# A change to a kernel

A Trainium2 kernel in Tile. Each change is traced through the code before it is run; then its result is given, and at the end why.

## The inputs

From the reference program:

~~~python
D_MODEL = 1024
BATCH = 1
SEQ = 256
DEPTH = 2
N_EVEN = (DEPTH + 1) // 2
N_ODD = DEPTH // 2
N_NORMS = 6
D_FF = ((8 * D_MODEL // 3 + 127) // 128) * 128
FFN_RES = 0.5
SB_HEADS = 8
SB_HEAD_DIM = 64
SB_WIDTH = SB_HEADS * SB_HEAD_DIM
SB_BLOCK = 128
CONV_CH = D_MODEL // 2
CONV_WIDTH = 31
EVEN_IN = 3 * SB_WIDTH + 2 * CONV_CH
EVEN_OUT = SB_WIDTH + CONV_CH
GLA_HEADS = 4
GLA_KEY = D_MODEL // 2
GLA_VAL = D_MODEL
GLA_DK = GLA_KEY // GLA_HEADS
GLA_DV = GLA_VAL // GLA_HEADS
GATE_RANK = 16
GATE_TAU = 16.0
GLA_CHUNK = 64
ODD_IN = 2 * GLA_KEY + 2 * GLA_VAL + GATE_RANK
NORM_EPS = 1e-6
DEPTH_2 = 1
N_HEADS_A = 8
HEAD_DIM_A = 64
ROT_DIM = HEAD_DIM_A // 4
ROPE_THETA = 500000.0
N_HEADS_IDX = 8
HEAD_DIM_IDX = 64
TOPK_MAX = 256
Q_BLOCK = 128
N_HEADS_R = 4
HEAD_DIM_RK = 128
HEAD_DIM_RV = 256
RET_CHUNK = 128
RET_THETA = 10000.0
D_FF_2 = 2816
NEG = -1e30
D_IN = sum(SPLIT_SIZES)
_drawn_inputs = setup_inputs
def setup_inputs(seed=0):
    out = dict(first_inputs(seed))
    for name, value in second_inputs(seed + 1).items():
        if name != "x":
            out[name + "_2"] = value
    return out
def setup_inputs(seed=0):
    import zlib
    import numpy as np
    out = dict(_drawn_inputs(seed))
    spreads = {}
    factors = {'conv_ln_b': 3.476,
     'gla_b_gate': 8.0,
     'b_ada_2': 8.0,
     'norm1_w_2': 8.0,
     'gn_w_2': 8.0,
     'norm2_w_2': 8.0,
     'final_norm_w_2': 2.85}
    for name, (base, spread) in spreads.items():
        noise = np.random.default_rng([zlib.crc32(name.encode()), seed]).standard_normal(out[name].shape)
        drawn = base * np.exp(spread * noise) if base else spread * noise
        out[name] = __import__('jax').numpy.asarray(drawn.astype(out[name].dtype))
    for name, factor in factors.items():
        out[name] = (out[name] * factor).astype(out[name].dtype)
    return out
~~~

## The kernel

This version passes the check below. Parts that the changes do not touch are left out, as marked.

~~~python
from contextlib import ExitStack
import numpy as np
import concourse.bass as bass
import concourse.tile as tile
from concourse import mybir
from concourse._compat import with_exitstack
F32 = mybir.dt.float32
F32R = mybir.dt.float32r
U8 = mybir.dt.uint8
I32 = mybir.dt.int32
AF = mybir.ActivationFunctionType
ALU = mybir.AluOpType
AX = mybir.AxisListType.X
S = 256
D = 1024
FF = 2816
NJ = FF // 256
EPS = 1e-6
NEG = -1e30
CW = 31
WCH = 1024
NRAW = 4
NS4 = 28
NS2 = 16
NH = 3
TB = (5, 6)
KO = (0, 4, 1, 5, 2, 6, 3, 7)
TD, TP, TC = (3, 2), 3, ((5, 6), (5, 6), (4, 6), (4, 5))
PRE = (1, 1, 2)
PRT = (0, 0, 2)
PRF = (0, 0, 2)
CT, CS = (2, 2), (0, 1)
CU = (2, 0, 1, 2)
DEPTH = (14, (10, 9), (10, 10), (10, 10))
NT = 2
LO, CL = ((1, 0), (1, 1)), 1
PG = 5
SV = 3
NA = 3
LC = (1, 2, 1, 2, 2, 2, 2, 2)
NW = 8
KS = (1, 3, 5, 7)
TE = (2, 0, 4, 4)
MAGIC = 0x5f3759df
W2 = dict(qa=0, ka=512, va=1024, iq=1536, ik=2048, iw=2112, qr=2120, kr=2632,
          vr=3144, gr=4168, ga=5192, gb=6216)
def constants():
    c = {}
    i = np.arange(128)
    c["c_ntri"] = -(i[:, None] >= i[None, :]).astype(np.float32)
    zm = np.zeros((128, 384), np.float32)
    zm[:, :128] = np.where(i[:, None] < i[None, :], 0.0, NEG)
    zm[:, 256:] = zm[:, :128]
    c["c_zmask"] = zm
    c["c_causal"] = np.where(i[None, :] <= i[:, None], 0.0, NEG).astype(np.float32)
    sel = np.zeros((128, 8, 128), np.float32)
    t = i[None, :]
    j = i[:, None]
    for l in range(7):
        n = 64 >> l
        up = (t // n) % 2 == 1
        s = j
        sel[:, 1 + l] = ((s // (2 * n) == t // (2 * n)) & ((s // n) % 2 == 0) & up).astype(np.float32)
    sel[:, 0] = (i[:, None] == i[None, :]).astype(np.float32)
    lev = np.stack([np.stack([(j <= t) & (j // 64 == t // 64)] * 2, 1), np.stack([j > t, j <= t], 1)], 2)
    c["c_lev"] = lev.reshape(128, 2, 256).astype(np.float32) / np.float32(16.0)
    c["c_sel"] = sel
    c["c_fold"] = (i[:, None] % 32 == i[None, :] % 32).astype(np.float32)
    pos = np.arange(S, dtype=np.float32)
    inv = (1.0 / (np.float32(500000.0) ** (np.arange(0, 16, 2, dtype=np.float32) / np.float32(16)))).astype(np.float32)
    ang = (pos[:, None] * inv[None, :]).astype(np.float32)
    cos, sin = np.cos(ang).astype(np.float32).T, np.sin(ang).astype(np.float32).T
    rc = np.ones((128, S), np.float32)
    rs = np.zeros((128, S), np.float32)
    for b in (0, 64):
        rc[b:b + 8] = cos
        rc[b + 8:b + 16] = cos
        rs[b:b + 8] = -sin
        rs[b + 8:b + 16] = sin
    c["c_rope"] = np.stack([rc, rs], 1)
    inv = (1.0 / (np.float32(10000.0) ** (np.arange(0, 128, 2, dtype=np.float32) / np.float32(128)))).astype(np.float32)
    ang = (pos[:, None] * inv[None, :]).astype(np.float32)
    cos, sin = np.cos(ang).astype(np.float32).T, np.sin(ang).astype(np.float32).T
    c["c_rot"] = np.stack([np.tile(cos, (2, 1)), np.tile(sin, (2, 1))], 1)
    lg = np.log(np.float32(1.0) - np.float32(2.0) ** (-5.0 - np.arange(4, dtype=np.float32))).astype(np.float32)
    dec = np.zeros((128, 4, 384), np.float32)
    diff = (t - j).astype(np.float32)
    for h in range(4):
        a = np.where(diff >= 0, np.exp(lg[h] * np.maximum(diff, 0)), 0.0)
        dec[:, h, :128] = a
        dec[:, h, 256:] = a
        dec[:, h, 128:256] = np.exp(lg[h] * (127.0 - j)) * np.exp(lg[h] * (t + 1.0))
    c["c_dec"] = (dec * np.float32(128 ** -0.5)).astype(np.float32)
    return {k: np.ascontiguousarray(v, dtype=np.float32) for k, v in c.items()}
def weight_plan(a):
    plan = []
    def cols(name, w, c0, n, k0=0, nk=8):
        plan.append((name, w[k0 * 128:(k0 + nk) * 128, c0:c0 + n].rearrange("(k p) c -> p k c", p=128), nk, n))
    def tall(name, w, c0):
        for k0 in (0, 4):
            cols(name, w, c0, 256, k0, 4)
    def wide(name, w, c0=0, n=1024, nk=8):
        for cc in range(c0, c0 + n, 512):
            for k0 in range(0, nk, 2):
                cols(name, w, cc, 512, k0, 2)
    def tail(name, w):
        for k0 in range(0, 8, 2):
            for cc in (0, 512):
                cols(name, w, cc, 512, k0, 2)
    def ffn(wa, wb, b0, wo):
        for j in range(NJ + 1):
            if j == 0:
                for k0 in (0, 4):
                    cols("fa", wa, 0, 256, k0, 4)
                    cols("fb", wb, b0, 256, k0, 4)
            elif j < NJ:
                tall("fa", wa, j * 256)
                tall("fb", wb, b0 + j * 256)
            for i in range(2 if 0 < j <= NJ - NH else 2 * NH if j == NJ else 0):
                cols("fo", wo, 0, 1024, 2 * (min(j - 1, NJ - NH)) + i, 1)
    w1, w1o, w2, w2o = a["ffn1_w_in"], a["ffn1_w_out"], a["ffn2_w_in"], a["ffn2_w_out"]
    ffn(w1[0], w1[0], FF, w1o[0])
    hw = a["hyb_w_in"][0]
    wide("hv", hw, 1024, 512)
    for c in range(2):
        tall("hu", hw, 1536 + 256 * c)
        tall("hg", hw, 2048 + 256 * c)
    for c in range(2):
        tall("hq", hw, 256 * c)
# ... lines 130 to 165 left out
    def __init__(self, xh, xl):
        self.h, self.l = xh, xl
        self.r = None
        self.rb = None
@with_exitstack
def block_kernel(ctx: ExitStack, tc: tile.TileContext, a: dict, out: bass.AP, upto: int = 99):
    nc = tc.nc
    pe, act, dve, pool = nc.tensor, nc.scalar, nc.vector, nc.gpsimd
    const = ctx.enter_context(tc.tile_pool(name="const", bufs=1))
    raws = ctx.enter_context(tc.tile_pool(name="raws", bufs=NRAW))
    sm = ctx.enter_context(tc.tile_pool(name="sm", bufs=4))
    wk = ctx.enter_context(tc.tile_pool(name="wk", bufs=1))
    ps = ctx.enter_context(tc.tile_pool(name="ps", bufs=8, space=bass.MemoryType.PSUM))
    ctx.enter_context(tc.manual_schedule())
    def pb():
        return ps.tile([128, 512], F32, tag="pb", name="pb")
    def pp():
        return [pb(), pb()]
    def x8(shape, dt=F32R, name="x8"):
        return wk.tile(shape, dt, tag="x8", name=name, bufs=4)
    def s4(shape, dt=F32, name="s4"):
        return wk.tile(shape, dt, tag="s4", name=name, bufs=NS4)
    def s2(shape, dt=F32, name="s2"):
        return wk.tile(shape, dt, tag="s2", name=name, bufs=NS2)
    plan = weight_plan(a)
    raw_t, cv_t = {}, {}
    pos = {"dma": 0, "cv": 0, "use": 0, "depth": DEPTH[0]}
    side = []
    def feed_dma(n):
        while pos["dma"] < min(n, len(plan)):
            i = pos["dma"]
            _, src, nk, n_ = plan[i]
            r = raws.tile([128, WCH], F32, tag="raw", name="raw")
            nc.sync.dma_start(r[:, :nk * n_].rearrange("p (k c) -> p k c", k=nk), src)
            raw_t[i] = r
            pos["dma"] += 1
    def feed_cv(n, lo_on=dve):
        while pos["cv"] < min(n, len(plan)):
            i = pos["cv"]
            feed_dma(i + NRAW)
            _, _, nk, n_ = plan[i]
            r = raw_t.pop(i)[:, :nk * n_]
            hi = s4([128, WCH], F32R, name="hi")
            lo = s4([128, WCH], F32R, name="lo")
            hv, lv = hi[:, :nk * n_], lo[:, :nk * n_]
            if plan[i][0] in ("rq", "rk"):
                r = r.rearrange("p (k h u f) -> p k h u f", k=nk, h=2, u=2)
                hv, lv = (z.rearrange("p (k u h f) -> p k h u f", k=nk, h=2, u=2) for z in (hv, lv))
                parts = [(hv[:, :, :, u], lv[:, :, :, u], r[:, :, :, u]) for u in range(2)]
            else:
                parts = [(hv, lv, r)]
            for hv, lv, r in parts:
                act.activation(hv, r, AF.Copy)
                lo_on.tensor_tensor(lv, r, hv, op=ALU.subtract)
            cv_t[i] = tuple(z[:, :nk * n_].rearrange("p (k c) -> p k c", k=nk) for z in (hi, lo))
            pos["cv"] += 1
    def nxt(*names, ahead=True):
        i = pos["use"]
        for d_, nm in enumerate(names):
            assert plan[i + d_][0] == nm, (plan[i + d_][0], nm)
        n = i + len(names)
        feed_cv(max(n, min(i - 1 + pos["depth"], pos["cv"] + len(names) + 1)) if ahead else n)
        pos["use"] += len(names)
        for _ in names:
            for f in list(side):
                f()
        r = [cv_t.pop(i + d_) for d_ in range(len(names))]
        return r if len(r) > 1 else r[0]
    def catch_up(n, lo_on=dve):
        feed_cv(min(pos["use"] - 1 + pos["depth"], pos["cv"] + n), lo_on)
    def mm3(o, lh, ll, rh, rl, start, stop):
        pe.matmul(o, lh, rh, start=start, stop=False)
        pe.matmul(o, lh, rl, start=False, stop=False)
        pe.matmul(o, ll, rh, start=False, stop=stop)
    def tsl(t):
        return slice(t * 128, (t + 1) * 128)
    rows = const.tile([128, 3, 128], F32, name="rows")
    cols_ = const.tile([128, 3, 128], F32, name="cols")
    ident = const.tile([128, 128], F32, name="ident")
    ones = const.tile([128, 128], F32, name="ones")
    h = const.tile([128, 2, D], F32, name="h")
    nc.sync.dma_start(h[:, 0], a["x"][0, 0:128, :])
    act.dma_start(rows[0:96, 0, :], a["norm_g"].rearrange("l n (k p) -> (l n k) p", p=128))
    act.preload_act_table_set("silu_and_others")
    feed_dma(4)
    nc.sync.dma_start(h[:, 1], a["x"][0, 128:256, :])
    dve.memset(rows[:, 1:], 0.0)
    pool.memset(ident, 1.0)
    pool.affine_select(ident, ident, pattern=[[-1, 128]], compare_op=ALU.is_equal, fill=0.0, base=0,
                       channel_multiplier=1)
    dve.memset(ones, 1.0)
    eps = const.tile([128, 1], F32, name="eps")
    dve.memset(eps, EPS)
    def row_load(b, r0, src):
        pool.dma_start(rows[r0:r0 + src.shape[0], b, :], src)
    def col_load(b, n):
        p0 = pb()
        pe.transpose(p0[:, :n], rows[:n, b, :], ident[:n, :n])
        dve.tensor_copy(cols_[:, b, :n], p0[:, :n])
    def late_rows():
        row_load(2, 0, a["norm1_w_2"].rearrange("(k p) -> k p", p=128))
        row_load(2, 8, a["norm2_w_2"].rearrange("(k p) -> k p", p=128))
        row_load(2, 16, a["c_2"].rearrange("o (k p) -> (o k) p", p=128))
        row_load(2, 24, a["conv_dw_b"].rearrange("o (k p) -> (o k) p", p=128))
        row_load(2, 28, a["conv_ln_g"].rearrange("o (k p) -> (o k) p", p=128))
        row_load(2, 32, a["conv_ln_b"].rearrange("o (k p) -> (o k) p", p=128))
        row_load(2, 36, a["b_ada_2"].rearrange("(k p) -> k p", p=128))
        row_load(1, 0, a["conv_dw_w"][0].rearrange("w (k p) -> (w k) p", p=128))
    def gcol(l, n):
        c0 = (l * 6 + n) * 8
        return cols_[:, 0, c0:c0 + 8]
    def brow(src):
        t = s4([128, D], name="brow")
        pool.dma_start(t, bass.AP(tensor=src.tensor, offset=src.offset, ap=[[0, 128], [1, D]]))
        return t
    def rsqrt1(eng, ss, m, neps):
        v = sm.tile([128, 1], F32, tag="rs_v", name="rs_v")
        vh = sm.tile([128, 1], F32, tag="rs_h", name="rs_h")
        y = sm.tile([128, 1], F32, tag="rs_y", name="rs_y")
        t = sm.tile([128, 1], F32, tag="rs_t", name="rs_t")
        eng.tensor_scalar(v, ss[:, 0:1], ss[:, 1:2], neps, op0=ALU.add, op1=ALU.add)
        eng.tensor_scalar(y.bitcast(I32), v.bitcast(I32), -0.5, float(MAGIC + (m << 23)), op0=ALU.mult, op1=ALU.add)
        if eng is dve:
            dve.tensor_scalar(vh, v, 0.5 * 4.0 ** -m, None, op0=ALU.mult)
            for _ in range(3):
                dve.scalar_tensor_tensor(t, in0=y, scalar=vh, in1=y, op0=ALU.mult, op1=ALU.mult)
                dve.scalar_tensor_tensor(y, in0=t, scalar=1.5, in1=y, op0=ALU.subtract, op1=ALU.mult, reverse0=True)
        else:
            pool.tensor_scalar(vh, v, -0.5 * 4.0 ** -m, None, op0=ALU.mult)
            for _ in range(3):
                pool.tensor_tensor(t, y, y, op=ALU.mult)
                pool.tensor_scalar(t, t, vh, 1.5, op0=ALU.mult, op1=ALU.add)
                pool.tensor_tensor(y, y, t, op=ALU.mult)
        return y
    def rsqrtn(v, n, big=False):
        mk = (lambda nm: s2([128, n], name=nm)) if big else (lambda nm: sm.tile([128, n], F32, tag=nm, name=nm))
        y, t = mk("rn_y"), mk("rn_t")
        dve.tensor_scalar(y.bitcast(I32), v.bitcast(I32), -0.5, float(MAGIC), op0=ALU.mult, op1=ALU.add)
        for _ in range(3):
            dve.scalar_tensor_tensor(t, in0=y, scalar=0.5, in1=y, op0=ALU.mult, op1=ALU.mult)
            dve.tensor_tensor(t, t, v, op=ALU.mult)
            dve.scalar_tensor_tensor(y, in0=t, scalar=1.5, in1=y, op0=ALU.subtract, op1=ALU.mult, reverse0=True)
        return y
    def sumsq1(ss, i, src, scale=1.0):
        sq = s2([128, 512], name="sq")
        act.activation(sq, src, AF.Square, scale=scale, accum_out=ss[:, i:i + 1])
    def sumsq(src2):
        ss = sm.tile([128, 2], F32, tag="ss", name="ss")
        for i in range(2):
            sumsq1(ss, i, src2[i])
        return ss
    def add_normed(t, f, gb, m, rin=None):
        tm = [s2([128, 512], name="tm") for _ in range(2)]
        def gain(i):
            g_ = gb[:, i * 512:(i + 1) * 512]
            if rin is None:
                dve.tensor_tensor(tm[i], f[i], g_, op=ALU.mult)
            else:
                dve.scalar_tensor_tensor(tm[i], in0=f[i], scalar=rin, in1=g_, op0=ALU.mult, op1=ALU.mult)
        def add(i):
            hv = h[:, t, i * 512:(i + 1) * 512]
            dve.scalar_tensor_tensor(hv, in0=tm[i], scalar=r, in1=hv, op0=ALU.mult, op1=ALU.add)
        ss = sm.tile([128, 2], F32, tag="ss", name="ss")
        sc1 = 1.0 if rin is None else rin
        sumsq1(ss, 0, f[0], sc1)
        gain(0)
        yield
        sumsq1(ss, 1, f[1], sc1)
        r = rsqrt1(dve, ss, m, D * EPS)
        add(0)
        gain(1)
        add(1)
    def add_gated(t, f, g):
        for i in range(2):
            hv = h[:, t, i * 512:(i + 1) * 512]
            tm = s2([128, 512], name="tm")
            dve.tensor_tensor(tm, f[i], g[:, i * 512:(i + 1) * 512], op=ALU.mult)
            dve.tensor_tensor(hv, hv, tm, op=ALU.add)
            if i == 0:
                yield
    def h_trans(nz, t, halves):
        if 0 in halves:
            nz.p = pp()
        for i in halves:
            for k in range(4):
                c0 = i * 512 + k * 128
                pe.transpose(nz.p[i][:, k * 128:(k + 1) * 128], h[:, t, c0:c0 + 128], ident)
    class Lazy:
        early = False
        def __init__(self, g):
            self.g = g
            self.x = Norm(x8([128, 8, S], name="xh"), x8([128, 8, S], name="xl"))
            self.x.r = [None, None]
        def trans(self, t, halves=(0, 1)):
            h_trans(self, t, halves)
        def spread(self, t=0):
            pass
        def evac(self, t):
            for k in KO:
                self.evac1(t, k)
        def evac1(self, t, k):
                x, sl = self.x, tsl(t)
                pk = self.p[k // 4][:, (k % 4) * 128:(k % 4 + 1) * 128]
                gk = self.g[:, k:k + 1]
                act.activation(x.h[:, k, sl], pk, AF.Copy, scale=gk)
                dve.scalar_tensor_tensor(x.l[:, k, sl], in0=pk, scalar=gk, in1=x.h[:, k, sl],
                                         op0=ALU.mult, op1=ALU.subtract)
        def scale(self, t):
            ss = sumsq([h[:, t, :512], h[:, t, 512:]])
            self.x.r[t] = rsqrt1(pool, ss, 5, D * EPS)
        def rows(self):
            p = pb()
            for t in range(2):
                dg = s2([128, 128], name="dg")
                act.activation(dg, ident, AF.Copy, scale=self.x.r[t])
                pe.matmul(p[:, tsl(t)], ones, dg, start=True, stop=True)
            self.x.rb = s2([128, S], name="rb")
            dve.tensor_copy(self.x.rb, p[:, :S])
    class Shifted:
        early = True
        def __init__(self, g, shift, fill):
            self.g, self.sh, self.fill = g, shift, fill
            self.x = Norm(x8([128, 8, S], name="xh"), x8([128, 8, S], name="xl"))
        def trans(self, t, halves=(0, 1)):
            h_trans(self, t, halves)
            if 1 not in halves:
                return
            r = rsqrt1(dve, sumsq([h[:, t, :512], h[:, t, 512:]]), 5, D * EPS)
            self.pg = [s2([128, 4, 128], name="pg") for _ in range(2)]
            for k in range(8):
                if k == PG:
                    self.dg = s2([128, 128], name="dg")
                    act.activation(self.dg, ident, AF.Copy, scale=r)
                act.activation(self.pg[k // 4][:, k % 4], self.p[k // 4][:, (k % 4) * 128:(k % 4 + 1) * 128], AF.Copy,
                               scale=self.g[:, k:k + 1])
        def spread(self, t=0):
            if t:
                self.late = self.fill[1]()
            self.q = pb()
            pe.matmul(self.q[:, :128], ones, self.dg, start=True, stop=True)
        def evac(self, t):
            x, sl = self.x, tsl(t)
            rb = self.q[:, None, :128]
            def scaled(k0, k1):
                v = self.pg[k0 // 4][:, k0 % 4:k0 % 4 + k1 - k0]
                dve.tensor_tensor(v, v, rb.to_broadcast([128, k1 - k0, 128]), op=ALU.mult)
            scaled(0, 1)
            scaled(1, 4)
            for k in range(8):
# ... lines 415 to 419 left out
                dve.scalar_tensor_tensor(x.l[:, k, sl], in0=fu, scalar=sk, in1=x.h[:, k, sl],
                                         op0=ALU.add, op1=ALU.subtract)
            (self.late if t else self.fill[0]())()
        def scale(self, t):
            pass
        def rows(self):
            pass
# ... lines 427 to 432 left out
        for _ in fin(0):
# ... lines 434 to 449 left out
        for _ in f1:
# ... lines 451 to 453 left out
    def rows_T(t, src, xh, xl, halves=(0, 1)):
        sl = tsl(t)
        p = {i: pb() for i in halves}
        for i in halves:
            for k in range(4):
                pe.transpose(p[i][:, k * 128:(k + 1) * 128], src[:, (4 * i + k) * 128:(4 * i + k + 1) * 128], ident)
        for i in halves:
            pk = p[i].rearrange("p (k c) -> p k c", k=4)
            act.activation(xh[:, 4 * i:4 * i + 4, sl], pk, AF.Copy)
            dve.tensor_tensor(xl[:, 4 * i:4 * i + 4, sl], pk, xh[:, 4 * i:4 * i + 4, sl], op=ALU.subtract)
    def split_sb(hi, lo, full):
        act.activation(hi, full, AF.Copy)
        dve.tensor_tensor(lo, full, hi, op=ALU.subtract)
    def wproj2(o, chs, x):
        for i in range(2):
            cs = slice(i * 128, (i + 1) * 128)
            for half in range(2):
                for k in range(4):
                    kk = 4 * half + k
                    mm3(o[:, i * S:(i + 1) * S], chs[half][0][:, k, cs], chs[half][1][:, k, cs],
                        x.h[:, kk], x.l[:, kk], kk == 0, kk == 7)
    def wp(name, x):
        p = pb()
        wproj2(p, nxt(name, name), x)
        return p
    def two(z):
        return z.rearrange("p (c s) -> p c s", c=2)
    def bc2(z):
        return z[:, None, :].to_broadcast([128, 2, S])
    def smm(o, t, ch, k0, nk, xh, xl):
        for k in range(ch[0].shape[1]):
            kk = k0 + k
            mm3(o, xh[:, kk, tsl(t)], xl[:, kk, tsl(t)], ch[0][:, k], ch[1][:, k], kk == 0, kk == nk - 1)
    def sproj(o, name, xh, xl, nk=8):
        for k0 in range(0, nk, 2):
            ch = nxt(name)
            for t in range(2):
                smm(o(t), t, ch, k0, nk, xh, xl)
    def sproj_ab(o, name, xh, xl, nk=8, mid=None):
        chs = nxt(*[name] * (nk // 2), ahead=mid is None)
        for t in range(2):
            for i, ch in enumerate(chs):
                if t == 0 and i == nk // 2 - 1 and mid:
                    mid.trans(1, [0])
                smm(o(t), t, ch, 2 * i, nk, xh, xl)
            if t == 0 and mid:
                mid.trans(1, [1])
                mid.evac(1)
                mid.scale(1)
                catch_up(CU[3])
    def sproj_tail(name, xh, xl):
# ... lines 505 to 508 left out
        def one(t, n, i):
            smm(f[t][n], t, chs[i][n], 2 * i, 8, xh, xl)
        def part(leave=()):
            i = len(chs)
            chs[i] = nxt(name, name)
            for t in range(2):
                for n in range(2):
                    if (t, n) not in leave:
                        todo[t][n].remove(i)
                        one(t, n, i)
        def pieces():
            i0 = len(chs)
            cs = nxt(*[name] * (2 * (4 - i0)), ahead=False)
            for i in range(i0, 4):
                chs[i] = cs[2 * (i - i0):2 * (i - i0) + 2]
            return lambda t: [(lambda n=n, i=i: one(t, n, i)) for n in range(2) for i in todo[t][n]]
        return f, part, pieces
    mod = const.tile([128, 48], F32, name="mod")
    part = const.tile([128, 192], F32, name="part")
    sc = const.tile([128, 8], F32, name="sc")
    ada = {"i": 0, "acc": None}
    w_ada = a["w_ada_2"]
    NAD = 96
    def ada_step():
# ... lines 533 to 542 left out
        else:
            dve.scalar_tensor_tensor(ada["acc"], in0=t, scalar=sc[:, kt:kt + 1], in1=ada["acc"],
                                     op0=ALU.mult, op1=ALU.add)
        if kt == 7:
            tr = s2([128, 512], name="adatr")
            dve.transpose(tr, ada["acc"])
            dve.tensor_reduce(part[:, cb * 16:(cb + 1) * 16], tr.rearrange("p (j r) -> p j r", r=32), axis=AX, op=ALU.add)
        if i == NAD - 1:
            fold = s2([128, 128], name="fold")
            pool.dma_start(fold, a["c_fold"])
            ada["fold"] = fold
    def ada_sum():
        if "fold" in ada:
            p = pb()
            pe.matmul(p[:, :192], ada.pop("fold"), part, start=True, stop=True)
            pv = p[:, :192].rearrange("p (c g) -> p c g", g=4)
            for g in range(4):
                ps_ = slice(32 * g, 32 * g + 32)
                dve.tensor_tensor(mod[ps_], pv[ps_, :, g], cols_[ps_, 2, 36:84], op=ALU.add)
    def gate_row(c0):
        g = s4([128, D], name="gate")
        def products(n):
            p = pb()
            for k in range(4):
                c = c0 + 4 * n + k
                pe.matmul(p[:, k * 128:(k + 1) * 128], mod[:, c:c + 1].to_broadcast([128, 128]), ident,
                          start=True, stop=True)
            return lambda: act.activation(g[:, n * 512:(n + 1) * 512], p, AF.Copy)
        return g, [lambda: products(0), lambda: products(1)]
    def ffn(nz, each=None):
        x = nz.x
        hp = {}
        def split_h(u):
            hh, hl = s2([128, 2, S], F32R, name="hh"), s2([128, 2, S], F32R, name="hl")
            split_sb(hh, hl, u)
            return hh, hl
        chs = nxt("fa", "fb", "fa", "fb", ahead=False)
        pt, u0 = [], []
        for t in range(2):
            p = pp()
            ks = KO if t and not nz.early else range(8)
            for n_, kk in enumerate([*ks, None]):
                for g in range(2):
                    if kk is not None:
                        hi, lo = chs[2 * (kk // 4) + g]
                        pe.matmul(p[g][:, :S], x.h[:, kk, tsl(t)], hi[:, kk % 4], start=n_ == 0, stop=False)
                        pe.matmul(p[g][:, :S], x.h[:, kk, tsl(t)], lo[:, kk % 4], start=False, stop=False)
                    if n_:
                        k0 = ks[n_ - 1]
                        pe.matmul(p[g][:, :S], x.l[:, k0, tsl(t)], chs[2 * (k0 // 4) + g][0][:, k0 % 4], start=False,
                                  stop=kk is None)
                if t == 0 and n_ in TB:
                    nz.trans(1, [TB.index(n_)])
# ... lines 596 to 601 left out
        for t in range(2):
            sg = s2([128, S], name="sg")
            act.activation(sg, pt[t][0][:, :S], AF.Silu, scale=1.0 if x.r is None else x.r[t])
            u = s2([128, S], name="u")
            dve.tensor_tensor(u, sg, pt[t][1][:, :S], op=ALU.mult)
            u0.append(u)
        f = None
        def fpart(j, i, ch, t, n):
            hh, hl = hp[j]
            cs = slice(n * 512, (n + 1) * 512)
            mm3(f[t][n], hh[:, i, tsl(t)], hl[:, i, tsl(t)], ch[0][:, 0, cs], ch[1][:, 0, cs],
                j == 0 and i == 0, j == NJ - 1 and i == 1)
        for j in range(1, NJ):
# ... lines 615 to 626 left out
            sg = s2([128, 2, S], name="sg")
            if x.rb is None:
                act.activation(sg, two(pa), AF.Silu)
            else:
# ... lines 631 to 633 left out
            wproj2(pb_, chb, x)
            if f is None:
                f = [pp(), pp()]
            if j < NJ - NH + 1:
# ... lines 638 to 649 left out
        def pieces(t):
            def part(j, n):
                for i in range(2):
                    fpart(j, i, cho[2 * (j - NJ + NH) + i], t, n)
            return [(lambda j=j, n=n: part(j, n)) for n in range(2) for j in range(NJ - NH, NJ)]
        return f, pieces
    def even_mixer(nz):
        x = nz.x
        v = s4([128, 2, 512], name="v")
        pv = pp()
        sproj_ab(lambda t: pv[t], "hv", x.h, x.l, mid=nz)
        for t in range(2):
            act.activation(v[:, t], pv[t], AF.Copy, scale=x.r[t])
# ... lines 663 to 679 left out
        def tap(c, k, on_dve):
# ... lines 681 to 683 left out
            if on_dve:
                o = yb[c // 2] if k % 2 else y[:, c]
                if k == 0:
                    dve.tensor_scalar(o, src, w, b, op0=ALU.mult, op1=ALU.add)
                elif k == 1:
                    dve.tensor_scalar(o, src, w, None, op0=ALU.mult)
                else:
                    dve.scalar_tensor_tensor(o, in0=src, scalar=w, in1=o, op0=ALU.mult, op1=ALU.add)
                if k == CW - 1:
                    dve.tensor_tensor(o, o, yb[c // 2], op=ALU.add)
            elif k == 0:
                act.activation(y[:, c], src, AF.Identity, scale=w, bias=b)
            else:
# ... lines 697 to 700 left out
                act.activation(pt, src, AF.Copy, scale=w)
                pool.tensor_tensor(y[:, c], y[:, c], pt, op=ALU.add)
        calls = []
        def conv_some(n=None, m=TP):
            if n is None:
                n = TD[len(calls) % len(TD)]
                calls.append(n)
            for q, n_ in ((dq, n), (aq, m)):
                for _ in range(min(n_, len(q))):
                    tap(*q.pop(0))
        for c in range(2):
# ... lines 712 to 724 left out
            dq += [(2 * c, k, True) for k in range(CW)]
            aq += [(2 * c + 1, k, False) for k in range(CW)]
            if c == 0:
                side.append(conv_some)
# ... lines 729 to 733 left out
        def qk(c, mid=()):
            p = wp("hq", x)
            for f in mid:
                f()
            dve.scalar_tensor_tensor(qT[:, 2 * c:2 * c + 2], in0=two(p), scalar=0.125, in1=bc2(x.rb),
                                     op0=ALU.mult, op1=ALU.mult)
            p = wp("hk", x)
            dve.tensor_tensor(kT[:, 2 * c:2 * c + 2], two(p), bc2(x.rb), op=ALU.mult)
        def logits(hp, pz, last):
            for i in range(2):
                pe.matmul(pz[i][:, :384], idr, zmask, start=True, stop=False)
            for c0, c1, s_ in ((0, 256, 0), (256, 384, 128)):
                for i in range(2):
                    o = 64 * i
                    pe.matmul(pz[i][:, c0:c1], kT[o:o + 64, hp, s_:s_ + 128], qT[o:o + 64, hp, s_:],
                              start=False, stop=last and c0 > 0)
        def z_(hp):
            pz = pp()
            logits(hp, pz, True)
            st[hp] = pz
        def e_(hp):
            pz = st[hp]
            e = s4([128, 2, 384], name="ze")
            for i in range(2):
                act.activation(e[:, i], pz[i][:, :384], AF.Abs)
            act.activation(e, e, AF.Exp, scale=-1.0)
            act.activation(e, e, AF.Ln, bias=1.0)
            conv_some(TE[hp], 0)
            for i in range(2):
                dve.scalar_tensor_tensor(e[:, i], in0=pz[i][:, :384], scalar=0.0, in1=e[:, i],
                                         op0=ALU.max, op1=ALU.add)
            st[hp] = pz, e
        def c_(hp):
            pz, e = st[hp]
            w = s4([128, 2, 384], name="zw")
            logits(hp, pz, False)
            for i in range(2):
                pe.matmul(pz[i][:, 0:256], ntri, e[:, i, 0:256], start=False, stop=False)
                pe.matmul(pz[i][:, 128:256], nones, e[:, i, 256:384], start=False, stop=False)
                pe.matmul(pz[i][:, 256:384], ntri, e[:, i, 256:384], start=False, stop=True)
            for i in range(2):
                act.activation(w[:, i], pz[i][:, :384], AF.Exp)
            st[hp] = w
        def o_(hp):
            w = st.pop(hp)
            po = pb()
            for i in range(2):
                o = 64 * i
                hs = slice((2 * hp + i) * 64, (2 * hp + i + 1) * 64)
                pe.matmul(po[o:o + 64, 0:256], v[:, 0, hs], w[:, i, :256], start=True, stop=False)
                pe.matmul(po[o:o + 64, 128:256], v[:, 1, hs], w[:, i, 256:], start=False, stop=True)
            act.activation(mh[:, hp], po[:, :S], AF.Copy)
            dve.tensor_tensor(ml[:, hp], po[:, :S], mh[:, hp], op=ALU.subtract)
        pm, pq = [], []
        def conv_mean():
            pm.append(pb())
            for c in range(4):
                pe.matmul(pm[0][:, :S], mean1, y[:, c], start=c == 0, stop=c == 3)
            for c in range(4):
                dve.tensor_tensor(y[:, c], y[:, c], pm[0][:, :S], op=ALU.subtract)
                act.activation(y2[:, c], y[:, c], AF.Square)
        def conv_var():
# ... lines 796 to 802 left out
            t = s2([128, S], name="rst")
            dve.scalar_tensor_tensor(t, in0=pq[0][:, :S], scalar=EPS, in1=rs, op0=ALU.add, op1=ALU.mult)
            dve.scalar_tensor_tensor(t, in0=t, scalar=0.5, in1=rs, op0=ALU.mult, op1=ALU.mult)
            dve.scalar_tensor_tensor(rs, in0=t, scalar=1.5, in1=rs, op0=ALU.subtract, op1=ALU.mult, reverse0=True)
            for c in range(4):
                dve.tensor_tensor(y[:, c], y[:, c], rs, op=ALU.mult)
# ... lines 809 to 812 left out
        def z01():
            for hp in range(2):
                z_(hp)
                e_(hp)
# ... lines 817 to 843 left out
    def odd_mixer(nz):
# ... lines 845 to 849 left out
        def evac_v(pv, n):
            for t in range(2):
                act.activation(v[t][:, n * 512:(n + 1) * 512], pv[t], AF.Copy, scale=x.r[t])
        pv = pp()
        sproj_ab(lambda t: pv[t], "gv", x.h, x.l, mid=nz)
        evac_v(pv, 0)
        sel = s2([128, 8, 128], U8, name="sel")
# ... lines 857 to 875 left out
        def qk(c):
            p = wp("gq", x)
            if c == 0:
                nz.rows()
                dve.tensor_tensor(glr[:16], pl[:16, :S], x.rb[:16], op=ALU.mult)
            dve.scalar_tensor_tensor(qT[:, 2 * c:2 * c + 2], in0=two(p), scalar=128 ** -0.5, in1=bc2(x.rb),
                                     op0=ALU.mult, op1=ALU.mult)
            p = wp("gk", x)
            dve.tensor_tensor(kT[:, 2 * c:2 * c + 2], two(p), bc2(x.rb), op=ALU.mult)
# ... lines 885 to 897 left out
        for t in range(2):
            dve.scalar_tensor_tensor(ge[:, t], in0=pu[t], scalar=0.0, in1=ge[:, t], op0=ALU.min, op1=ALU.subtract)
        gh, gl = s4([128, 2, 512], F32R, name="gh"), s4([128, 2, 512], F32R, name="gl")
        split_sb(gh, gl, ge)
        qk(1)
        def keep_level(l, p):
            for t in range(2):
                dve.copy_predicated(sc_[:, t], sel[:, l:l + 1].to_broadcast([128, 4, 128]),
                                    p[t].rearrange("p (h c) -> p h c", h=4))
        cs, last = s4([128, 4, S], name="cs"), s4([128, 4, S], name="last")
        exs = {}
        def gate_sums():
            for t in range(2):
                p = pp()
                for hd in range(4):
                    o = p[hd // 2][:, (hd % 2) * 256:(hd % 2 + 1) * 256]
                    hs = slice(hd * 128, (hd + 1) * 128)
                    pe.matmul(o, gh[:, t, hs], lev[:, t], start=True, stop=False)
                    pe.matmul(o, gl[:, t, hs], lev[:, t], start=False, stop=True)
                for i in range(2):
                    pv = p[i].rearrange("p (h l c) -> p h l c", h=2, l=2)
                    act.activation(cs[:, 2 * i:2 * i + 2, tsl(t)], pv[:, :, 0], AF.Copy)
                    act.activation(last[:, 2 * i:2 * i + 2, tsl(t)], pv[:, :, 1], AF.Exp)
        def halves(z, n):
            z = z.rearrange("p h s -> p (h s)").rearrange("p (b u i) -> p b u i", u=2, i=n)
            return z[:, :, 0], z[:, :, 1]
        def with_qk(e, n, eng):
            (e0, e1), k0, q1 = halves(e, n), halves(kT, n)[0], halves(qT, n)[1]
            eng.tensor_tensor(e0, e0, k0, op=ALU.mult)
            eng.tensor_tensor(e1, e1, q1, op=ALU.mult)
        def decay(l):
            n = 64 >> l
# ... lines 930 to 933 left out
            mid = c0[:, :, n - 1:n].to_broadcast([128, 512 // n, n])
            pool.tensor_tensor(e0, mid, c0, op=ALU.subtract)
            if l:
                pool.tensor_tensor(e1, c1, mid, op=ALU.subtract)
                act.activation(ex, ex, AF.Exp)
            else:
# ... lines 940 to 968 left out
        def evac_r(pv, n, *ts):
            for t in ts or range(2):
                rv = sr[t][:, n * 512:(n + 1) * 512]
                act.activation(rv, pv[t], AF.Silu, scale=x.r[t])
                rv = rv.rearrange("p (h c) -> p h c", h=2)
                pool.tensor_tensor(rv, rv, gn[:, None, :].to_broadcast([128, 2, 256]), op=ALU.mult)
        gate_sums()
        level(0)
        steps = [lambda: decay(0), lambda: with_qk(last, 128, dve), lambda: decay(1), lambda: decay(2), lambda: level(1),
                 lambda: level(8), lambda: decay(3), lambda: level(2), lambda: level(3), lambda: decay(4),
                 lambda: level(4), lambda: decay(5), lambda: level(5), lambda: decay(6), lambda: level(6)]
        cuts = list(LC)
        def some_steps():
            for _ in range(cuts.pop(0) if cuts else 0):
                steps.pop(0)()
        side.append(some_steps)
        pv = pp()
        sproj(lambda t: pv[t], "gv", x.h, x.l)
        evac_v(pv, 1)
        pv = pp()
        sproj(lambda t: pv[t], "gr", x.h, x.l)
        evac_r(pv, 0)
        side.remove(some_steps)
# ... lines 992 to 996 left out
        def pov(t, hd):
            return po[t][hd // 2][:, (hd % 2) * 256:(hd % 2 + 1) * 256]
        rn, oy = [], [s4([128, D], name="oy") for _ in range(2)]
        for t in range(2):
            for hd in range(4):
                vs = slice(hd * 256, (hd + 1) * 256)
                if t:
                    pe.matmul(pov(t, hd), sx[:, hd], v[0][:, vs], start=True, stop=False)
                pe.matmul(pov(t, hd), sc_[:, t, hd], v[t][:, vs], start=not t, stop=True)
            ss = sm.tile([128, 4], F32, tag="ss4", name="ss4")
# ... lines 1007 to 1009 left out
            v2 = sm.tile([128, 4], F32, tag="v4", name="v4")
            dve.tensor_scalar(v2, ss, 1.0 / 256, EPS, op0=ALU.mult, op1=ALU.add)
            rn.append(rsqrtn(v2, 4))
        def gated(t, n):
            for hd in (2 * n, 2 * n + 1):
                vs = slice(hd * 256, (hd + 1) * 256)
                dve.scalar_tensor_tensor(oy[t][:, vs], in0=pov(t, hd), scalar=rn[t][:, hd:hd + 1], in1=sr[t][:, vs],
                                         op0=ALU.mult, op1=ALU.mult)
# ... lines 1018 to 1033 left out
    def second(nz):
        x = nz.x
        va = s4([128, 2, 512], name="va")
        vr = [s4([128, D], name="vr") for _ in range(2)]
        chs = nxt(*["va"] * 4, ahead=False)
        ch2 = []
        for t in range(2):
# ... lines 1041 to 1043 left out
            if t == 0:
                ch2 = nxt(*["rv"] * 4, ahead=False)
            for i, ch in enumerate(ch2):
                if t == 0 and i in (1, 2):
# ... lines 1048 to 1082 left out
        def roped(dst, xs):
            xs, pf = xs
            n = dst.shape[1]
            t1 = s2([128, 2, S], name="rt1")
            t2 = s2([128, 2, S], name="rt2")
            dve.tensor_tensor(t1[:, :n], xs[:, :n], rope[:, 0:1].to_broadcast([128, n, S]), op=ALU.mult)
            dve.tensor_tensor(t2[:, :n], pf[:, :n], rope[:, 1:2].to_broadcast([128, n, S]), op=ALU.mult)
            dve.tensor_tensor(dst, t1[:, :n], t2[:, :n], op=ALU.add)
        iqT, ikT, iws = s4([128, 4, S], name="iqT"), s2([128, S], name="ikT"), s2([128, 2, 8], name="iws")
        ch = nxt("ik")
# ... lines 1093 to 1095 left out
        iwT = s2([128, S], name="iwT")
        dve.tensor_scalar(iwT[64:72], p[0][64:72, :S], float(np.float32(8 ** -0.5)), None, op0=ALU.mult)
        xk = rope_in(p[0][:64, None, :S])
        xq = rope_in(two(wp("iq", x)))
# ... lines 1100 to 1107 left out
        def index_scores(t):
            n = (t + 1) * 128
            scr = s2([128, S], name="score")
            def scores(hq):
# ... lines 1112 to 1116 left out
                for i in range(2):
                    act.activation(rl[:, i, :n], p[i][:, :n], AF.Relu, scale=0.125)
                    w = iws[:, t, 2 * hq + i:2 * hq + i + 1]
                    if hq == 0 and i == 0:
                        dve.tensor_scalar(scr[:, :n], rl[:, i, :n], w, 0.0, op0=ALU.mult, op1=ALU.add)
                    else:
                        dve.scalar_tensor_tensor(scr[:, :n], in0=rl[:, i, :n], scalar=w, in1=scr[:, :n],
                                                 op0=ALU.mult, op1=ALU.add)
            def top8():
                m8 = sm.tile([128, 8], F32, tag="m8", name="m8")
                dve.max(out=m8, in_=scr[:, :n])
                dve.match_replace(out=scr[:, :n], in_to_replace=m8, in_values=scr[:, :n], imm_value=-3e38)
            def keep():
                dve.tensor_scalar(kb[:, t, :n], scr[:, :n], -2e38, NEG, op0=ALU.is_gt, op1=ALU.mult)
                dve.tensor_tensor(kb[:, t, n - 128:n], kb[:, t, n - 128:n], causal, op=ALU.min)
            def diag():
                dve.tensor_tensor(scr[:, n - 128:n], scr[:, n - 128:n], causal, op=ALU.add)
            return [(lambda hq=hq: scores(hq)) for hq in range(4)] + [diag] + [top8] * 8 + [keep]
        ta, tb = index_scores(0), index_scores(1)
        for i in range(len(ta)):
            tasks += [tb[i], ta[i]]
        def some_tasks(n=NT):
            for _ in range(min(n, len(tasks))):
                tasks.pop(0)()
        qk = {}
        for c in range(2):
            for nm_ in ("rq", "rk"):
# ... lines 1144 to 1153 left out
                o = s2([128, 2, S], name=nm_)
                pool.tensor_tensor(o[:, 0], t1[:, 0], t2[:, 1], op=ALU.subtract)
                pool.tensor_tensor(o[:, 1], t2[:, 0], t1[:, 1], op=ALU.add)
                qk[nm_, c] = o
        for c in range(2):
            nc.sync.dma_start(dec[c], a["c_dec"][:, 2 * c:2 * c + 2])
        for n in range(2):
            if n:
                pv = pp()
                sproj(lambda t: pv[t], "rv", x.h, x.l)
                for t in range(2):
                    act.activation(vr[t][:, n * 512:(n + 1) * 512], pv[t], AF.Copy)
# ... lines 1166 to 1177 left out
        for n in range(2):
            pv = pp()
            sproj(lambda t: pv[t], "rg", x.h, x.l)
            for t in range(2):
                sv = sg[t][:, n * 512:(n + 1) * 512]
# ... lines 1183 to 1185 left out
        def ret_out(t):
            po = pp()
            for hd in range(4):
# ... lines 1189 to 1191 left out
                if t:
                    pe.matmul(o, w[:, 128:256], vr[0][:, vs], start=True, stop=False)
                    pe.matmul(o, w[:, 256:384], vr[1][:, vs], start=False, stop=True)
                else:
                    pe.matmul(o, w[:, 0:128], vr[0][:, vs], start=True, stop=True)
            pov = [po[hd // 2][:, (hd % 2) * 256:(hd % 2 + 1) * 256] for hd in range(4)]
            bs = sm.tile([128, 4, 6], F32, tag="bs", name="bs")
            mv = sm.tile([128, 4, 2], F32, tag="mv", name="mv")
# ... lines 1200 to 1203 left out
            v4 = sm.tile([128, 4], F32, tag="v4", name="v4")
            dve.tensor_scalar(v4, mv[:, :, 1], EPS, None, op0=ALU.add)
            r = rsqrtn(v4, 4)
            nmr = sm.tile([128, 4], F32, tag="nmr", name="nmr")
            dve.scalar_tensor_tensor(nmr, in0=mv[:, :, 0], scalar=-1.0, in1=r, op0=ALU.mult, op1=ALU.mult)
# ... lines 1209 to 1230 left out
        def logits(hq, t):
# ... lines 1232 to 1237 left out
            for i in range(2):
                dve.scalar_tensor_tensor(lg[:, i, :n], in0=p[i][:, :n], scalar=0.125, in1=kb[:, t, :n],
                                         op0=ALU.mult, op1=ALU.add)
            nm = sm.tile([128, 2], F32, tag="nm", name="nm")
            dve.tensor_reduce(nm, lg[:, :, :n], axis=AX, op=ALU.max, negate=True)
            lgs[hq, t] = lg, nm
        def probs(hq, t):
            n = (t + 1) * 128
            lg, nm = lgs[hq, t]
            su = sm.tile([128, 2], F32, tag="su", name="su")
            for i in range(2):
                act.activation(lg[:, i, :n], lg[:, i, :n], AF.Exp, bias=nm[:, i:i + 1], accum_out=su[:, i:i + 1])
            ri = sm.tile([128, 2], F32, tag="ri", name="ri")
            dve.reciprocal(ri, su)
            for i in range(2):
                pool.tensor_scalar(lg[:, i, :n], lg[:, i, :n], ri[:, i:i + 1], None, op0=ALU.mult)
# ... lines 1254 to 1268 left out
        def att_out(hq):
            w = pts.pop(hq)
            po = pb()
            for i in range(2):
                o = 64 * i
                hs = slice((2 * hq + i) * 64, (2 * hq + i + 1) * 64)
                pe.matmul(po[o:o + 64, 0:256], va[:, 0, hs], w[:, i, 0:256], start=True, stop=False)
                pe.matmul(po[o:o + 64, 128:256], va[:, 1, hs], w[:, i, 256:384], start=False, stop=True)
            act.activation(mh[:, hq], po[:, :S], AF.Copy)
            dve.tensor_tensor(ml[:, hq], po[:, :S], mh[:, hq], op=ALU.subtract)
        att = [[]]
        att.append([lambda: rows_T(0, oy[0], oh, ol), lambda: roped(qT[:, 2:4], xq)])
        att.append([lambda: rows_T(1, oy[1], oh, ol), lambda: roped(kT[:, 2:4], xk)])
        for u in range(11):
            att.append([(probs_T, u - 2), (logits, u)])
            att.append([(probs, u)] + ([(att_out, u - 3)] if u % 2 else []))
        def some_att(n=1):
            for _ in range(min(n, len(att))):
                for f in att.pop(0):
                    if not isinstance(f, tuple):
                        f()
                    elif 0 <= f[1] < 8:
                        f[0](f[1] // 2, *([f[1] % 2] if f[0] is not att_out else []))
        gbt = [s4([128, D], name="gb") for _ in range(2)]
        def gates(dst, name, n):
            pv = pp()
            sproj(lambda t: pv[t], name, x.h, x.l)
            for t in range(2):
                act.activation(dst[t][:, n * 512:(n + 1) * 512], pv[t], AF.Sigmoid)
# ... lines 1298 to 1300 left out
        for n in range(2):
            pv = pp()
            sproj(lambda t: pv[t], "rp", oh, ol)
            for t in range(2):
                gv = gbt[t][:, n * 512:(n + 1) * 512]
# ... lines 1306 to 1311 left out
        f = [pp(), pp()]
        sproj(lambda t: f[t][0], "ap", mh, ml, nk=4)
        chs = nxt("ap", "ap")
        xh3, xl3 = x8([128, 8, S], name="wh"), x8([128, 8, S], name="wl")
        for t in range(2):
            for i in range(2):
                smm(f[t][1], t, chs[i], 2 * i, 4, mh, ml)
            for n in range(2):
                gv = ga[t][:, n * 512:(n + 1) * 512]
                dve.tensor_tensor(gv, f[t][n], gv, op=ALU.mult)
                dve.tensor_tensor(gv, gv, gbt[t][:, n * 512:(n + 1) * 512], op=ALU.add)
        for t in range(2):
            rows_T(t, ga[t], xh3, xl3)
        f, _, pieces = sproj_tail("wo", xh3, xl3)
        return f, pieces()
    def dump():
        for t in range(2):
            nc.sync.dma_start(out[0, t * 128:(t + 1) * 128, :], h[:, t])
    def sc_init():
        act.activation(sc, cols_[:, 2, 16:24], AF.Silu)
    started = []
    def each():
        started.append(1)
        if len(started) == 1:
            late_rows()
            return
        if len(started) == 2:
            col_load(1, 124)
            col_load(2, 84)
            sc_init()
        for _ in range(NA):
            ada_step()
    nz = Lazy(gcol(0, 0))
    warm = pb()
    for _ in range(NW):
# ... lines 1347 to 1352 left out
    for k in range(8):
        nz.evac1(0, k)
        for i in (k // 4 * 2, k // 4 * 2 + 1):
            hi, lo = (z[:, k % 4] for z in cv_t[i])
            rv = raw_t[i][:, k % 4 * 256:(k % 4 + 1) * 256]
            act.activation(hi, rv, AF.Copy)
            (pool if i % 2 and k in KS else dve).tensor_tensor(lo, rv, hi, op=ALU.subtract)
    for i in range(4):
        raw_t.pop(i)
    pos["cv"] = 4
    nz.scale(0)
    for i in range(6):
# ... lines 1365 to 1375 left out
        else:
            assert ada["i"] == NAD
            A1 = const.tile([128, 8], F32, name="A1")
            dve.scalar_tensor_tensor(A1, in0=mod[:, 8:16], scalar=1.0, in1=cols_[:, 2, 0:8], op0=ALU.add, op1=ALU.mult)
            g1, fill = gate_row(16)
            nz = Shifted(A1, mod[:, 0:8], fill)
        boundary(pieces, lambda t: add_normed(t, f[t], gb, 5 if s == 1 else 4, rin[t]), nz, PRT if s == 1 else PRF)
        if upto == i:
            dump()
# ... lines 1385 to 1387 left out
    A2 = const.tile([128, 8], F32, name="A2")
    dve.scalar_tensor_tensor(A2, in0=mod[:, 32:40], scalar=1.0, in1=cols_[:, 2, 8:16], op0=ALU.add, op1=ALU.mult)
    g2, fill = gate_row(40)
    nz = Shifted(A2, mod[:, 24:32], fill)
    boundary(pieces, lambda t: add_gated(t, f[t], g1), nz, PRE)
    if upto == 6:
        dump()
# ... lines 1395 to 1397 left out
    for t in range(2):
        for q in pieces(t):
            q()
        for _ in add_gated(t, f[t], g2):
# ... lines 1402 to 1408 left out
        dve.tensor_scalar(y[0], y[0], r, None, op0=ALU.mult)
        for i, eng in enumerate((nc.sync, act)):
            eng.dma_start(out[0, t * 128:(t + 1) * 128, i * 512:(i + 1) * 512], y[i])
    assert pos["use"] == len(plan)
_INS = ['x', 'norm_g', 'ffn1_w_in', 'ffn1_w_out', 'ffn2_w_in', 'ffn2_w_out', 'hyb_w_in', 'hyb_w_out', 'conv_dw_w',
# ... lines 1414 to 1416 left out
def kernel(**inputs):
    import concourse.bacc as _bacc
    from concourse.bass_utils import run_bass_kernel_spmd as _run
    nc = _bacc.Bacc("TRN2", target_bir_lowering=False, num_devices=1)
    arrays, args = {}, {}
    given = {n: np.ascontiguousarray(inputs[n]) for n in _INS}
    given.update(constants())
    for name, v in given.items():
        arrays[f"in_{name}_dram"] = v
        args[name] = nc.dram_tensor(f"in_{name}_dram", v.shape, mybir.dt.from_np(v.dtype), kind="ExternalInput").ap()
    o = nc.dram_tensor("out_0_dram", (1, S, D), F32, kind="ExternalOutput").ap()
# ... lines 1428 to 1432 left out
~~~

## The check

Each version is built for the chip and then run in the instruction-level simulator with its race detector on. The run must end, and the outputs must be finite and agree with the reference within bounds. A version can fail by a data race, a semaphore race, a deadlock, NaN or inf, wrong values, a read of memory that it has not written, or a refusal by the build. The simulator fills memory that was never written with NaN and refuses most reads of bytes that still belong to an earlier tile. Tile gives a tile its slot at its first write; tiles of one tag take their slots in the order in which the code first writes them, while other ready work may be reordered; a deadlock over slots is found when the kernel is built.

## Change 1, to the kernel above

~~~diff
--- before.py
+++ after.py
@@ -7,7 +7,6 @@
 F32 = mybir.dt.float32
 F32R = mybir.dt.float32r
 U8 = mybir.dt.uint8
-I32 = mybir.dt.int32
 AF = mybir.ActivationFunctionType
 ALU = mybir.AluOpType
 AX = mybir.AxisListType.X
@@ -41,7 +40,6 @@
 NW = 8
 KS = (1, 3, 5, 7)
 TE = (2, 0, 4, 4)
-MAGIC = 0x5f3759df
 W2 = dict(qa=0, ka=512, va=1024, iq=1536, ik=2048, iw=2112, qr=2120, kr=2632,
           vr=3144, gr=4168, ga=5192, gb=6216)
 def constants():
@@ -256,6 +254,8 @@
     dve.memset(ones, 1.0)
     eps = const.tile([128, 1], F32, name="eps")
     dve.memset(eps, EPS)
+    mhalf = const.tile([128, 4], F32, name="mhalf")
+    dve.memset(mhalf, -0.5)
     def row_load(b, r0, src):
         pool.dma_start(rows[r0:r0 + src.shape[0], b, :], src)
     def col_load(b, n):
@@ -280,31 +280,14 @@
         return t
     def rsqrt1(eng, ss, m, neps):
         v = sm.tile([128, 1], F32, tag="rs_v", name="rs_v")
-        vh = sm.tile([128, 1], F32, tag="rs_h", name="rs_h")
         y = sm.tile([128, 1], F32, tag="rs_y", name="rs_y")
-        t = sm.tile([128, 1], F32, tag="rs_t", name="rs_t")
         eng.tensor_scalar(v, ss[:, 0:1], ss[:, 1:2], neps, op0=ALU.add, op1=ALU.add)
-        eng.tensor_scalar(y.bitcast(I32), v.bitcast(I32), -0.5, float(MAGIC + (m << 23)), op0=ALU.mult, op1=ALU.add)
-        if eng is dve:
-            dve.tensor_scalar(vh, v, 0.5 * 4.0 ** -m, None, op0=ALU.mult)
-            for _ in range(3):
-                dve.scalar_tensor_tensor(t, in0=y, scalar=vh, in1=y, op0=ALU.mult, op1=ALU.mult)
-                dve.scalar_tensor_tensor(y, in0=t, scalar=1.5, in1=y, op0=ALU.subtract, op1=ALU.mult, reverse0=True)
-        else:
-            pool.tensor_scalar(vh, v, -0.5 * 4.0 ** -m, None, op0=ALU.mult)
-            for _ in range(3):
-                pool.tensor_tensor(t, y, y, op=ALU.mult)
-                pool.tensor_scalar(t, t, vh, 1.5, op0=ALU.mult, op1=ALU.add)
-                pool.tensor_tensor(y, y, t, op=ALU.mult)
+        eng.tensor_scalar(v, v, 4.0 ** -m, None, op0=ALU.mult)
+        pool.tensor_tensor(y, v, mhalf[:, :1], op=ALU.pow)
         return y
-    def rsqrtn(v, n, big=False):
-        mk = (lambda nm: s2([128, n], name=nm)) if big else (lambda nm: sm.tile([128, n], F32, tag=nm, name=nm))
-        y, t = mk("rn_y"), mk("rn_t")
-        dve.tensor_scalar(y.bitcast(I32), v.bitcast(I32), -0.5, float(MAGIC), op0=ALU.mult, op1=ALU.add)
-        for _ in range(3):
-            dve.scalar_tensor_tensor(t, in0=y, scalar=0.5, in1=y, op0=ALU.mult, op1=ALU.mult)
-            dve.tensor_tensor(t, t, v, op=ALU.mult)
-            dve.scalar_tensor_tensor(y, in0=t, scalar=1.5, in1=y, op0=ALU.subtract, op1=ALU.mult, reverse0=True)
+    def rsqrtn(v, n):
+        y = sm.tile([128, n], F32, tag="rn_y", name="rn_y")
+        pool.tensor_tensor(y, v, mhalf[:, :n], op=ALU.pow)
         return y
     def sumsq1(ss, i, src, scale=1.0):
         sq = s2([128, 512], name="sq")
~~~

### Trace

1. Hunks in the diff's order.
 - The names `I32` and `MAGIC` go.
 - A const tile `mhalf`, [128, 4] fp32, is added, with `dve.memset(mhalf, -0.5)`.
 - `rsqrt1` loses the tags `rs_h` and `rs_t`, the integer seed and three Newton rounds. It now scales `v` in place on `eng` and writes `y` (tag `rs_y`) with a GpSimd `tensor_tensor` of op `pow`.
 - `rsqrtn` loses the parameter `big`, the tag `rn_t` and its rounds. It writes `y` (tag `rn_y`) with the same GpSimd `pow`.
 - No PSUM tile is touched, and no semaphore is written by hand.

2. Removed names. Is `I32` or `MAGIC` read anywhere else?
 - In the printed text both stand only in `y.bitcast(I32)`, `v.bitcast(I32)`, `float(MAGIC + (m << 23))` and `float(MAGIC)`, all of them removed.
 - `conv_var` is partly left out: the lines that seed `rs` are unseen.
 - Its printed end is one straight Newton round over `pq[0]` plus `EPS`. No printed line there uses the removed names. The unseen seed is not guessed at.

3. Removed parameter. Does any call pass `big`?
 - The printed calls are `rsqrtn(v2, 4)` and `rsqrtn(v4, 4)`, both valid for `rsqrtn(v, n)`.
 - The unseen part of `conv_var` could hold another call, so this stays open only on unseen text.

4. Algebra of `rsqrt1`. Is the new result the old one?
 - The old Newton round is y <- y(1.5 - 0.5·4^-m·v·y²), whose fixed point is y = (v·4^-m)^-0.5. The seed's `m << 23` adds m to the exponent, a factor 2^m, which fits.
 - The new code forms v·4^-m and raises it to -0.5.
 - With m = 5 and neps = 1024·1e-6, v/1024 = mean square + 1e-6, and y is the RMS reciprocal.
 - With m = 4, v/256 = 4·(mean square + eps), and y is half of that reciprocal. The FFN residual factor 0.5 is kept as before.
 - The GpSimd branch of the old code used `vh` = -0.5·4^-m·v and then added 1.5: the same fixed point. All paths agree.

5. Algebra of `rsqrtn`.
 - The old fixed point is v^-0.5, and so is the new one.
 - Callers add the epsilon first: `dve.tensor_scalar(v2, ss, 1.0 / 256, EPS, ...)` and `dve.tensor_scalar(v4, mv[:, :, 1], EPS, ...)`.

6. Could `pow` meet a zero or negative base and give inf or NaN?
 - In `rsqrt1`, `v` is a sum of squares plus `neps`, and every printed call passes D·EPS = 0.001024. After division by 1024 the base is at least 1e-6, so y is at most 1000.
 - `v2` comes from `ss`, whose filling lines are left out, but its division by 256 plus EPS reads as a mean square.
 - `v4` is a variance plus 1e-6.
 - Every base that can be formed from printed lines is positive.

7. Operand order. `pool.tensor_tensor(y, v, mhalf[:, :1], op=ALU.pow)` must mean v to the power -0.5.
 - The printed use `lo_on.tensor_tensor(lv, r, hv, op=ALU.subtract)` must give r - hv for the low part of the split, so in0 is the left operand. The base is therefore `v` and the exponent is `mhalf`.

8. Legality of the GpSimd operands.
 - `v`, `mhalf` and `y` are all SBUF tiles from `sm` and `const`. GpSimd may not touch PSUM, and no PSUM operand appears.
 - In `rsqrt1` with `eng` = GpSimd, `ss` is an `sm` tile, also in SBUF.
 - All three operands are fp32 from partition 0, 128 rows. The shapes are [128, 1] three times, or [128, 4] three times with `mhalf[:, :4]`.
 - The Trainium skill does not say whether GpSimd's `tensor_tensor` accepts `pow`. It describes that instruction as a software loop on the Q7 cores, which is compatible but no proof. This is the open risk of the build.

9. First write of `mhalf`.
 - `dve.memset(mhalf, -0.5)` fills all four columns before `rsqrt1` is even defined, ahead of the first call in `nz.scale(0)`. The memset is on VectorE and the reader on GpSimd.
 - Tile tracks the read after write and emits the wait. The tile is const with bufs=1 and is never rewritten.

10. Ordering of the new chain.
 - For `eng` = dve, `v` is written by VectorE, rewritten in place by VectorE, then read by GpSimd. `y` is then read by VectorE (`scalar=r` in `add`) or by ScalarE (`scale=r`).
 - Each hop is a tracked tile access, and `manual_schedule` does not take tracked dependencies away in any printed line. The GpSimd loop that used to order t and y internally is gone along with its tiles.
 - For `eng` = GpSimd, `v` is written by one Pool instruction and read by the next. The skill warns that Pool instructions are no barrier across cores. Here each core k reads its own partitions 16k..16k+15, which it wrote itself, so no cross-core stale read arises. Tile also tracks the dependency.

11. Slots, four per tag.
 - The order of `v`, then `y`, is unchanged. The first write of `y` stays in the same call, before any return.
 - Calls 1 to 4 fill the `rs_y` slots. Call 5 waits for the readers of call 1's `y`, the same readers as before.
 - A later call waits until one of the four slots is free. Users such as `self.x.r[t]` keep `y` alive as long as before.
 - `v` now has its last reader on GpSimd, and the next `v` in that slot waits on that read, four calls later in code.

12. Deadlock. Could GpSimd wait on VectorE while VectorE waits on GpSimd?
 - In `add_normed`, `r = rsqrt1(dve, ...)` puts the `pow` after the VectorE scale in code, and `add(0)` after the `pow`.
 - Earlier GpSimd work, such as `pool.tensor_tensor(y[:, c], y[:, c], pt, ...)` in `tap`, waits only on producers emitted before it.
 - With slot releases also coming from earlier code, each edge points forward and no cycle closes. `boundary` is left out, but it interleaves these generators with other work.
 - The added cost is latency.

13. Shape at the consumers. `rn[t][:, hd:hd + 1]` for hd 0..3 stays inside [128, 4]. `in1=r` in `nmr` is [128, 4] against `mv[:, :, 0]`, also [128, 4].

14. Space. `mhalf` adds 16 bytes plus padding, while the tags `rs_h`, `rs_t` and `rn_t` leave `sm`. Growth is not positive in any way that matters.

15. Precision. The old three rounds bring a seed of a few percent down to fp32 rounding, and a sound fp32 `pow` lands at the same level. The consumers are norm scales, so a difference of a few units in the last place is a small common factor per row.

16. Weighing. No race, slot fault or value fault follows from the printed lines. The riskiest new access is GpSimd's `pow` on `v` and `mhalf`. Its bytes are closed by `dve.memset(mhalf, -0.5)` and the in-place scale of `v`; its opcode is not closed by any text. Unseen uses of the removed names would also refuse the build. The forecast is a pass, with a build refusal as the main alternative.

Verdict before the run: it passes the check (chance of passing: 74 in 100).

### Result

The version passed the check. It also gave the right result on a Trainium2 chip.

## Why change 1 passed

A near version was refused by the build:

~~~text
AssertionError: tensor_scalar on nc.gpsimd: op0=mult and op1=pow must each be one of bypass, add, subtract, mult, max, min, is_equal, is_gt, is_ge, is_le, is_lt, the Pool engine's TENSOR_SCALAR op set (neuron-cc: NCC_IXCG966 "Instruction engine check failed (Pool)"; a bit-vector op pair is a Vector-engine-only form there, NCC_IBIR766). not_equal and the bit-vector ops run on nc.vector.tensor_scalar; divide, pow, mod and abs_max on neither engine's tensor_scalar
  line 1409, in kernel: block_kernel(tc, args, o)
  line 1343, in block_kernel: nz.scale(0)
  line 355, in scale: self.x.r[t] = rsqrt1(pool, ss, 5, D * EPS)
[cut]
~~~

From that version to this one:

~~~diff
--- before.py
+++ after.py
@@ -255,4 +255,6 @@
     eps = const.tile([128, 1], F32, name="eps")
     dve.memset(eps, EPS)
+    mhalf = const.tile([128, 4], F32, name="mhalf")
+    dve.memset(mhalf, -0.5)
     def row_load(b, r0, src):
         pool.dma_start(rows[r0:r0 + src.shape[0], b, :], src)
@@ -281,9 +283,10 @@
         y = sm.tile([128, 1], F32, tag="rs_y", name="rs_y")
         eng.tensor_scalar(v, ss[:, 0:1], ss[:, 1:2], neps, op0=ALU.add, op1=ALU.add)
-        pool.tensor_scalar(y, v, 4.0 ** -m, -0.5, op0=ALU.mult, op1=ALU.pow)
+        eng.tensor_scalar(v, v, 4.0 ** -m, None, op0=ALU.mult)
+        pool.tensor_tensor(y, v, mhalf[:, :1], op=ALU.pow)
         return y
     def rsqrtn(v, n):
         y = sm.tile([128, n], F32, tag="rn_y", name="rn_y")
-        pool.tensor_scalar(y, v, -0.5, None, op0=ALU.pow)
+        pool.tensor_tensor(y, v, mhalf[:, :n], op=ALU.pow)
         return y
     def sumsq1(ss, i, src, scale=1.0):
~~~

The riskiest place is the opcode. The new reciprocal root is `pool.tensor_tensor(y, v, mhalf[:, :1], op=ALU.pow)`: both inputs are SBUF tensors, so `pow` goes through GpSimd's two-tensor instruction.

The near version wrote `pool.tensor_scalar(y, v, 4.0 ** -m, -0.5, op0=ALU.mult, op1=ALU.pow)`. Its build stopped at the first call, `nz.scale(0)`. The message gives the rule: the Pool engine's TENSOR_SCALAR op set has no `pow`, and `pow` is on neither engine's `tensor_scalar`. The same rule covers its `rsqrtn` line with `op0=ALU.pow`, which no run reached.

This version keeps only `mult` in `eng.tensor_scalar(v, v, 4.0 ** -m, None, op0=ALU.mult)`, which is in that set. The exponent therefore has to be a tensor, and `dve.memset(mhalf, -0.5)` writes all four columns before any reader.

The value holds because the removed rounds converge to (v·4^-m)^-0.5, which is what the scale and the `pow` compute. The base is positive because `neps` or `EPS` is added first. That `tensor_tensor` takes `pow` on GpSimd comes from the result, in the simulator and on the chip.

The trace in hindsight. The forecast was right. Steps 4 and 8 decided it; step 8 left the opcode open, and the result settles it.

Step 9 holds: the memset of `mhalf` stands before the definition of `rsqrt1` and before the first call in `nz.scale(0)`. Step 11 has a wrong fact: "The order of `v`, then `y`, is unchanged" is true, yet "the same readers as before" is not. The old `y` was also read by its own Newton rounds, which are gone. The outside readers are the same.

Step 14 says 16 bytes for `mhalf`: 4 columns of 4 bytes, correct.

Steps 2, 3, 6 and 12 leaned on left-out lines of `conv_var`, the filling of `ss` and `boundary`; the pass settles these doubts.

To carry over. When arithmetic moves to a GpSimd instruction, check each ALU op against the set of that exact instruction form: here `pow` is refused in `tensor_scalar` and accepted in `tensor_tensor`, with the exponent in a tile written beforehand.
